# A change to a kernel

A Trainium2 kernel in Tile for eight cores. Each change is traced through the code before it is run; then its result is given, and at the end why.

## The inputs

From the reference program:

~~~python
D_MODEL = 1024
BATCH = 1
SEQ = 512
DEPTH = 2
N_BRANCH = 4
HEAD_DIM = 64
BRANCH_WIDTH = D_MODEL // N_BRANCH
N_HEADS = BRANCH_WIDTH // HEAD_DIM
NORM_EPS = 1e-6
RW_DECAY_LORA = 64
RW_AAA_LORA = 64
RW_GATE_LORA = 128
RW_DECAY_SCALE = 0.606531
RW_LN_EPS = 64e-5
SB_BLOCK = 128
RET_CHUNK = 128
RET_GN_EPS = 1e-5
ROPE_BASE = 10000.0
CONV_WIDTH = 31
CONV_LN_EPS = 1e-5
D_FF = 2816
N_EXPERTS = 8
TOP_K = 2
D_FF_EXPERT = 1408
MOE_BLOCK = 256
RW_IN = 3 * BRANCH_WIDTH + RW_DECAY_LORA + RW_AAA_LORA + RW_GATE_LORA
SB_IN = 3 * BRANCH_WIDTH
RET_IN = 4 * BRANCH_WIDTH
CONV_IN = 2 * BRANCH_WIDTH
N_IN = RW_IN + SB_IN + RET_IN + CONV_IN
MIX_SPLITS = [RW_IN, RW_IN + SB_IN, RW_IN + SB_IN + RET_IN]
RW_SPLITS = [BRANCH_WIDTH, 2 * BRANCH_WIDTH, 3 * BRANCH_WIDTH,
             3 * BRANCH_WIDTH + RW_DECAY_LORA, 3 * BRANCH_WIDTH + RW_DECAY_LORA + RW_AAA_LORA]
kernel_name = "hybrid_rwkv7_stickbreak_retnet_conformer_moe"
~~~

The reference program's inputs, by name, type and shape, before any split over the cores:

~~~text
x: bfloat16 [1, 512, 1024]
norm_mix: bfloat16 [2, 1024]
w_in: bfloat16 [2, 1024, 3328]
rw_mu: bfloat16 [2, 1024]
rw_w0: bfloat16 [2, 256]
rw_w2: bfloat16 [2, 64, 256]
rw_a0: bfloat16 [2, 256]
rw_a2: bfloat16 [2, 64, 256]
rw_g2: bfloat16 [2, 128, 256]
rw_k_k: bfloat16 [2, 256]
rw_k_a: bfloat16 [2, 256]
rw_r_k: bfloat16 [2, 4, 64]
rw_ln_w: bfloat16 [2, 256]
rw_ln_b: bfloat16 [2, 256]
sb_q_norm: bfloat16 [2, 64]
sb_k_norm: bfloat16 [2, 64]
ret_gn: bfloat16 [2, 256]
conv_dw: bfloat16 [2, 31, 256]
conv_b: bfloat16 [2, 256]
conv_ln_w: bfloat16 [2, 256]
conv_ln_b: bfloat16 [2, 256]
w_gate: bfloat16 [2, 4, 1024, 1024]
w_branch: bfloat16 [2, 4, 256, 1024]
w_out: bfloat16 [2, 1024, 1024]
norm_ffn: bfloat16 [2, 1024]
ffn_w1: bfloat16 [1, 1024, 2816]
ffn_w3: bfloat16 [1, 1024, 2816]
ffn_w2: bfloat16 [1, 2816, 1024]
router: bfloat16 [1, 1024, 8]
moe_w1: bfloat16 [1, 8, 1024, 1408]
moe_w3: bfloat16 [1, 8, 1024, 1408]
moe_w2: bfloat16 [1, 8, 1408, 1024]
~~~

## The kernel

This version passes the check below. Parts that the changes do not touch are left out, as marked.

~~~python
import numpy as np
import ml_dtypes
from concourse import mybir
import concourse.bass as bass
BF = mybir.dt.bfloat16
F32 = mybir.dt.float32
AF = mybir.ActivationFunctionType
OP = mybir.AluOpType
ALL = ("core_a", "core_b", "hbm")
GROUPS = [list(range(8))]
S = 512
D = 1024
def input_shard_spec():
    return {
        "w_gate": (None, None, None, ALL),
        "w_branch": (None, None, None, ALL),
        "w_out": (None, None, ALL),
        "ffn_w1": (None, None, ALL),
        "ffn_w3": (None, None, ALL),
        "ffn_w2": (None, ALL, None),
        "moe_w1": (None, ALL, None, None),
        "moe_w3": (None, ALL, None, None),
        "moe_w2": (None, ALL, None, None),
    }
def _consts():
# ... lines 26 to 33 left out
    def bd(n):
        return ((s // n) == (t // n)).astype(np.float32)
# ... lines 36 to 39 left out
    c["dup2"] = np.tile(np.eye(64), (2, 2)).astype(bf)
    c["id4"] = np.tile(np.eye(128), (1, 2)).astype(bf)
# ... lines 42 to 47 left out
    rot = np.concatenate([cs, cs, -sn, sn], 0).astype(np.float32)
# ... lines 49 to 80 left out
    c["iota"] = np.tile(np.arange(192, dtype=np.float32), (128, 1)).astype(bf)
    return c
def kernel(tc, ins, outs):
    nc = tc.nc
    V, A, G, T = nc.vector, nc.scalar, nc.gpsimd, nc.tensor
# ... lines 86 to 94 left out
    with tc.sbuf_pool(name="cst", bufs=1) as CP, tc.sbuf_pool(name="wt", bufs=1) as WP, \
# ... lines 96 to 99 left out
        def ps(shape=(128, 512), dt=F32, tag="po"):
            return (PR if tag == "pr" else PS).tile(list(shape), dt, name="bank_" + tag, tag=tag)
        def pr(shape=(128, 512), dt=F32):
            return ps(shape, dt, "pr")
        gate_to = [None]
        def wload(out, in_):
            d = nc.sync.dma_start(out=out, in_=in_)
            if gate_to[0]:
                tc.add_manual_dep(d.ins, gate_to[0], mybir.DependencyInfo(mybir.DependencyClass.Sync, mybir.DependencyReason.DATA),
                                  reason="after the exchange")
        def load(pool, name, shape, dt, src, tag=None):
            t_ = pool.tile(list(shape), dt, name=name, tag=tag or name, bufs=2 if tag == "wi" else 1)
            wload(t_[:], src)
            return t_
        def cload(name, dt, per_core=False):
            src = cd[name]
            shp = list(src.shape)
            if per_core:
                a = src[bass.ds(pid, 1)]
                return load(CP, "c_" + name, shp[1:], dt, a.rearrange("o p f -> (o p) f"))
            return load(CP, "c_" + name, shp, dt, src[:])
        xt = P.tile([128, 4, D], BF, name="xt", tag="big0")
# ... lines 122 to 124 left out
        identb = cload("ident", BF)
        pcol = {}
        nmb = CP.tile([128, 8], BF, name="nmb")
        nc.sync.dma_start(out=nmb[:], in_=ins["norm_mix"][0].rearrange("(j p) -> p j", p=128))
        for nm in ("norm_mix", "norm_ffn"):
            pcol[nm] = CP.tile([128, 2, 8], F32, name="pf_" + nm)
        V.tensor_copy(pcol["norm_mix"][:, 0], nmb[:])
        onesf = CP.tile([128, 1], F32, name="onesf")
        V.memset(onesf[:], 1.0)
        nhalf = CP.tile([128, 8], F32, name="nhalf")
        V.memset(nhalf[:], -0.5)
        onesb = CP.tile([128, 128], BF, name="onesb")
        V.memset(onesb[:], 1.0)
        w_in = ins["w_in"]
        COLS = [(0, 0, 64), (64, 256, 64), (128, 512, 64), (192, 1280, 64), (576, 2048, 64), (704, 1792, 64),
                (832, 1024, 64), (896, 2560, 64), (960, 1536, 64), (1024, 2304, 64)]
        def load_win_a(l):
            src = w_in[l].rearrange("(j p) c -> p j c", p=128)
            wi = WP.tile([128, 8, 1152], BF, name="wi", tag="wi", bufs=2)
            for dst, so, n in COLS[:2]:
                nc.sync.dma_start(out=wi[:, :, dst:dst + n], in_=src[:, :, bass.ds(h64 + so, n)])
            nc.sync.dma_start(out=wi[:, :, 256:512], in_=src[:, :, 768:1024])
            for dst, so, n in COLS[2:3]:
                nc.sync.dma_start(out=wi[:, :, dst:dst + n], in_=src[:, :, bass.ds(h64 + so, n)])
            return wi
        def load_win_b(l, wi, copy):
            src = w_in[l].rearrange("(j p) c -> p j c", p=128)
            for k, so in ((0, 2816), (1, 3072)):
                nc.sync.dma_start(out=wi[:, :, 1088 + 32 * k:1120 + 32 * k], in_=src[:, :, bass.ds(pid * 32 + so, 32)])
            for dst, so, n in COLS[3:]:
                nc.sync.dma_start(out=wi[:, :, dst:dst + n], in_=src[:, :, bass.ds(h64 + so, n)])
            wc = WP.tile([128, 8, 2, 4, 32], BF, name="wc")
            for s in range(4):
                copy(wc[:, :, :, s, :], wi[:, :, 1088:1152].rearrange("p j (k c) -> p j k c", k=2))
            for base in (576, 704):
                copy(wi[:, :, base + 64:base + 96], wi[:, :, base + 32:base + 64])
                copy(wi[:, :, base + 96:base + 128], wi[:, :, base:base + 32])
            return wc
        def load_merge(l):
            wg = WP.tile([128, 4, 8, 128], BF, name="wg")
            for i in range(4):
                wload(wg[:, i], ins["w_gate"][l, i].rearrange("(j p) c -> p j c", p=128))
            wb = WP.tile([128, 4, 4, 128], BF, name="wb")
            for i, base in ((0, 0), (1, 64), (2, 0), (3, 64)):
                wload(wb[base:base + 64, i], ins["w_branch"][l, i].rearrange("(h p) c -> p h c", p=64))
            wo = WP.tile([128, 8, 128], BF, name="wo")
            wload(wo[:], ins["w_out"][l].rearrange("(j p) c -> p j c", p=128))
            return wg, wb, wo
        def col(name, src, n, dyn=None, dup=False):
            f_ = CP.tile([128, 2], F32, name="pf_" + name)
            a = (src if dyn is None else src[:, bass.ds(dyn, n)]).rearrange("l c -> c l")
            for o in (0, 64)[:1 + dup]:
                nc.gpsimd.dma_start(out=f_[o:o + n, :], in_=a)
            pcol[name] = f_
        def mu_half(dst, off, n, dyn=True):
            mu = ins["rw_mu"]
            src = mu[:, bass.ds(h64g + off, n)] if dyn else mu[:, off:off + n]
            nc.gpsimd.dma_start(out=dst, in_=src.rearrange("l c -> c l"))
        def taps(l):
            for s in range(4):
                st = (30 - s) % 4
                n = 8 if s < 3 else 7
                src = ins["conv_dw"][l][st:31:4, bass.ds(pidg * 32, 32)]
                nc.gpsimd.dma_start(out=pcol["dw"][32 * s:32 * s + 32, l, 8 - n:8], in_=src.rearrange("m c -> c m"))
        def full(nm, l):
            nc.gpsimd.dma_start(out=pcol[nm][:, l], in_=ins[nm][l].rearrange("(j p) -> p j", p=128))
        def load_params_a():
            muf = CP.tile([128, 4, 2], F32, name="muf")
            omu = CP.tile([128, 4, 2], F32, name="omu")
            V.memset(muf[:], 0.0)
            pcol["mu"], pcol["omu"] = muf, omu
            mu_half(muf[0:64, 0, :], 0, 64)
            mu_half(muf[64:128, 0, :], 256, 64)
# ... lines 198 to 202 left out
            for nm in ("rw_w0", "rw_a0"):
                V.tensor_scalar(pcol[nm][0:64], pcol[nm][0:64], 0.5, None, op0=OP.mult)
            ka = CP.tile([64, 2], F32, name="omka")
            V.tensor_scalar(ka[:], pcol["rw_k_a"][0:64], -0.5, 1.0, op0=OP.mult, op1=OP.add)
            V.tensor_scalar(pcol["rw_k_a"][0:64], pcol["rw_k_a"][0:64], 0.5, None, op0=OP.mult)
            pcol["omka"] = ka
        def load_params_b():
            muf, omu = pcol["mu"], pcol["omu"]
            mu_half(muf[0:64, 1, :], 512, 64)
            mu_half(muf[:, 3, :], 896, 128, False)
            for q in (1, 3):
                V.tensor_scalar(omu[:, q], muf[:, q], -1.0, 1.0, op0=OP.mult, op1=OP.add)
            dwf = CP.tile([128, 2, 8], F32, name="dwf")
            V.memset(dwf[:], 0.0)
            pcol["dw"] = dwf
            taps(0)
        def load_params_c():
            col("conv_b", ins["conv_b"], 32, dyn=pidg * 32)
            col("sb_q_norm", ins["sb_q_norm"], 64)
            col("sb_k_norm", ins["sb_k_norm"], 64)
            col("rw_r_k", ins["rw_r_k"].rearrange("l h c -> l (h c)"), 64, dyn=h64g)
            for nm in ("rw_ln_w", "rw_ln_b", "ret_gn"):
                col(nm, ins[nm], 64, dyn=h64g)
            for nm in ("conv_ln_w", "conv_ln_b"):
                f_ = CP.tile([64, 2, 4], F32, name="pf_" + nm)
                for l in range(2):
                    nc.gpsimd.dma_start(out=f_[:, l], in_=ins[nm][l].rearrange("(j p) -> p j", p=64))
                pcol[nm] = f_
        def load_params_d():
            for nm in ("conv_ln_w", "conv_ln_b"):
                G.tensor_scalar(pcol[nm][:], pcol[nm][:], 0.5, None, op0=OP.mult)
        def load_params_e():
            full("norm_ffn", 0)
            full("norm_mix", 1)
            full("norm_ffn", 1)
            taps(1)
        def load_lora(l):
            w2 = WP.tile([128, 64], BF, name="rw2")
            a2 = WP.tile([128, 64], BF, name="ra2")
            g2 = WP.tile([128, 64], BF, name="rg2")
            wload(w2[0:64], ins["rw_w2"][l][:, bass.ds(h64, 64)])
            wload(a2[0:64], ins["rw_a2"][l][:, bass.ds(h64, 64)])
            wload(g2[:], ins["rw_g2"][l][:, bass.ds(h64, 64)])
            return w2, a2, g2
        def allgather(dst, src):
            with tc.collective(replica_groups=GROUPS, shared_outs=[dst[:]], sems=1) as cc:
                (rv,) = cc.sems
                inc = cc.remote_dma_broadcast_einops(dst[:], src[:], remote_sem=rv, repeat="R p f -> S p R f")
                cc.wait_inc(rv, inc, acquire=[dst[:]])
                return cc.triggers[-1].ins
        def alltoall(dst, src):
            with tc.collective(replica_groups=GROUPS, shared_outs=[dst[:]], sems=1) as cc:
                (rv,) = cc.sems
                inc = cc.remote_dma_broadcast_einops(dst[:], src[:], remote_sem=rv, rearrange="R p S f -> S p R f")
                cc.wait_inc(rv, inc, acquire=[dst[:]])
        pows = {}
        def rsqrt_cols(pool, src, n, nm):
            r = pool.tile([128, n], F32, name=nm)
            hi = pool.tile([128, n], BF, name=nm + "h")
            lo = pool.tile([128, n], BF, name=nm + "l")
            pows[nm] = G.tensor_tensor(r[:], src, nhalf[:, 0:n], op=OP.pow).ins
            V.tensor_copy(hi[:], r[:])
            V.tensor_tensor(lo[:], r[:], hi[:], op=OP.subtract)
            return hi, lo
        def bcast(out, parts, i0, n, m):
            for i in range(n):
                for k, r in enumerate(parts):
                    T.matmul(out[:, 128 * i:128 * i + 128], lhsT=r[:, i0 + i:i0 + i + 1].to_broadcast([128, m]), rhs=identb[:],
                             start=(k == 0), stop=(k == len(parts) - 1))
        RB = {"rf": 10, "sf": 4, "b1": 6, "rb": 12}
        def ring(tag, name, shape, dt=F32):
            return (R if tag[0] == "r" else F).tile(list(shape), dt, name=name, tag=tag, bufs=RB[tag])
        def t256(name, dt=F32, p=64, n=256):
            return ring("rf" if dt == F32 else "rb", name, [p, n], dt)
        xown = P.tile([128, S], F32, name="xown")
        hTp = P.tile([128, 8, S + 2], BF, name="hTp")
        V.memset(hTp[:, :, 0:2], 0.0)
        hT = hTp[:, :, 2:S + 2]
        zero1 = CP.tile([128, 1], F32, name="zero1")
        V.memset(zero1[:], 0.0)
        def first_norm():
            ss = P.tile([128, 4], F32, name="ss0")
            rs = P.tile([128, 4], F32, name="rs0")
            junk = P.tile([128, D], BF, name="junk", tag="big1")
            junk2 = P.tile([128, D], BF, name="junk2", tag="hid")
# ... lines 288 to 294 left out
            dg = F.tile([128, 4, 128], BF, name="dg0", tag="b1", bufs=RB["b1"])
            for b in range(4):
                V.tensor_scalar(dg[:, b], identb[:], rs[:, b:b + 1], None, op0=OP.mult)
            for j in range(8):
                p_ = pr() if j % 2 else ps()
                for b in range(4):
                    T.matmul(p_[:, 128 * b:128 * b + 128], lhsT=xt[:, b, 128 * j:128 * j + 128], rhs=dg[:, b], start=True, stop=True)
                if j % 2:
                    A.activation(hT[:, j], p_[:], AF.Copy, scale=pcol["norm_mix"][:, 0, j:j + 1])
                else:
                    V.tensor_scalar(hT[:, j], p_[:], pcol["norm_mix"][:, 0, j:j + 1], None, op0=OP.mult)
            p_ = ps((128, 512), BF)
            xo = P.tile([128, 4, 128], BF, name="xo", tag="send")
            V.tensor_copy(xo[:], xt[:, :, bass.ds(pidv * 128, 128)])
            for b in range(4):
                T.transpose(p_[:, 128 * b:128 * b + 128], xo[:, b], identb[:])
            V.tensor_copy(xown[:], p_[:])
            return pw.ins
        def row_rs(xg, nm):
            ss = P.tile([128, 4], F32, name=nm + "s")
            V.reduce_sum(ss[:], xg[:, :, S:S + 8].rearrange("p r (k b) -> p b r k", k=2), axis=mybir.AxisListType.XY)
            V.tensor_scalar(ss[:], ss[:], 1.0 / D, 1e-6, op0=OP.mult, op1=OP.add)
            rs = P.tile([128, 4], F32, name=nm)
            G.tensor_tensor(rs[:], ss[:], nhalf[:, 0:4], op=OP.pow)
            return rs
        def norm_from(xg, gain):
            rs = row_rs(xg, "nrs")
            rsb = P.tile([128, 4], BF, name="nrsb")
            V.tensor_copy(rsb[:], rs[:])
            xs = P.tile([128, 8, S], BF, name="xg2", tag="big2")
# ... lines 325 to 327 left out
            bcast(pb, (rsb,), 0, 4, 128)
            rr = ring("b1", "rr", [128, S], BF)
            A.activation(rr[:], pb[:], AF.Copy)
            for j in range(8):
                last = V.tensor_tensor(hT[:, j], xs[:, j], rr[:], op=OP.mult)
            return last
        def layer(l):
# ... lines 335 to 339 left out
            send = P.tile([128, S], BF, name="send", tag="send")
            mix = P.tile([128, 5632], BF, name="mix", tag="hid")
            def groupnorm(src, eps, nm, pool, yn, bank):
                st = pool.tile([128, 2, 6], F32, name=nm + "st")
                mv = pool.tile([128, 2, 2], F32, name=nm + "mv")
                rs = pool.tile([128, 2], F32, name=nm + "rs")
                for c in range(2):
                    V.bn_stats(st[:, c], src[:, c])
                for c in range(2):
                    V.bn_aggr(mv[:, c], st[:, c])
                V.tensor_scalar(rs[:], mv[:, :, 1], eps, None, op0=OP.add)
                pows[nm] = G.tensor_tensor(rs[:], rs[:], nhalf[:, 0:2], op=OP.pow).ins
                for c in range(2):
                    V.tensor_scalar(yn[:, c], src[:, c], mv[:, c, 0:1], rs[:, c:c + 1], op0=OP.subtract, op1=OP.mult)
                pT = bank((128, 256), BF)
                for c in range(2):
                    T.transpose(pT[0:64, 128 * c:128 * c + 128], yn[:, c], identb[:])
                return pT
            def projh(c0, m=128):
                p_ = pr()
                for j in range(8):
                    T.matmul(p_[0:m, 0:258], lhsT=wi[:, j, c0:c0 + m], rhs=hTp[:, j, bass.ds(o256, 258)], start=(j == 0), stop=(j == 7))
                return p_
            def proj(c0, m=128):
                p_ = ps()
                for j in range(8):
                    T.matmul(p_[0:m], lhsT=wi[:, j, c0:c0 + m], rhs=hT[:, j], start=(j == 0), stop=(j == 7))
                return p_
            def projq(c0):
                p_ = ps()
                for j in range(8):
                    T.matmul(p_[:, 0:256].rearrange("p (k i) -> p k i", k=4), lhsT=wi[:, j, c0:c0 + 128],
                             rhs=hT[:, j].rearrange("p (k i) -> p k i", k=4)[:, :, bass.ds(o64, 64)], start=(j == 0), stop=(j == 7))
                return p_
            def shifted(p_, n, idx, o):
                e = t256("sh", p=128)
                A.activation(e[0:n], p_[0:n, 2:258], AF.Copy, scale=pcol["omu"][0:n, idx, l:l + 1])
                V.scalar_tensor_tensor(o[0:n], p_[0:n, 1:257], pcol["mu"][0:n, idx, l:l + 1], e[0:n], op0=OP.mult, op1=OP.add)
                return o
            sbx = P.tile([128, 2048], F32, name="sbx", tag="big0")
            mtx = P.tile([128, 4096], BF, name="mtx", tag="big2")
            qs = sbx[0:64, 0:256]
            ks = sbx[0:64, 256:768]
            qn_ = sbx[0:64, 1540:1668].bitcast(BF)
            kn_ = sbx[0:64, 1668:1924].bitcast(BF)
            rk = shifted(projh(0), 128, 0, t256("rk", p=128))
# ... lines 386 to 388 left out
            kk0 = t256("kk0")
            V.tensor_scalar(kk0[:], k_, pcol["rw_k_k"][64:128, l:l + 1], None, op0=OP.mult)
            ksq0 = t256("ksq0")
            A.activation(ksq0[:], k_, AF.Square, scale=pcol["rw_k_k"][64:128, l:l + 1])
            tw = t256("tw", BF)
            A.activation(tw[0:64], wa[0:64], AF.Tanh)
            tw2 = t256("tw2", BF)
            V.tensor_copy(tw2[:], wa[64:128])
# ... lines 397 to 400 left out
            ss1 = R.tile([128, 2], F32, name="ss1")
            V.tensor_scalar(ss1[:], pn1[:, 0:2], 1e-24, None, op0=OP.max)
            vv = shifted(pvv, 64, 1, R.tile([64, 256], BF, name="vv"))
            vb = vv[:]
            gg = shifted(pgg, 128, 3, t256("gg", p=128))
            tg = R.tile([128, 256], BF, name="tg")
            A.activation(tg[:], gg[:], AF.Tanh, scale=0.5)
            rkk1 = rsqrt_cols(R, ss1[:], 2, "rs1")
            pz = pr()
            T.matmul(pz[0:64, 0:256], lhsT=w2t[0:64], rhs=tw[0:64], start=True, stop=True)
            mpz = T.matmul(pz[0:64, 256:512], lhsT=a2t[0:64], rhs=tw2[:], start=True, stop=True)
            lw = t256("lw")
            A.activation(lw[:], pz[0:64, 0:256], AF.Tanh, scale=0.5, bias=pc("rw_w0"))
            ta = t256("ta")
            A.activation(ta[:], pz[0:64, 256:512], AF.Tanh, scale=0.5, bias=pc("rw_a0"))
            V.tensor_scalar(lw[:], lw[:], -0.5 * 0.606531, -0.5 * 0.606531, op0=OP.mult, op1=OP.add)
            L_ = t256("L_")
# ... lines 418 to 424 left out
            Pi = t256("Pi")
            A.activation(Pi[:], L_[:], AF.Exp, scale=-1.0)
            Pp = t256("Pp")
            V.tensor_tensor(Pp[:], L_[:], lw[:], op=OP.subtract)
            exp_last = A.activation(Pp[:], Pp[:], AF.Exp)
            km = t256("km")
            G.tensor_scalar(km[:], ta[:], pc("rw_k_a"), pc("omka"), op0=OP.mult, op1=OP.add)
            kp = t256("kp")
            V.tensor_tensor(kp[:], k_, km[:], op=OP.mult)
            bb = t256("bb")
            V.scalar_tensor_tensor(bb[:], ta[:], 1.0, kk[:], op0=OP.add, op1=OP.mult)
            ar = R.tile([64, 2, 2, 128], BF, name="ar")
            be = t256("be", BF)
            V.tensor_tensor(ar[:, :, 0], v2(kk[:]), v2(Pp[:]), op=OP.mult)
            V.scalar_tensor_tensor(be[:], bb[:], 0.5, Pi[:], op0=OP.mult, op1=OP.mult)
            V.tensor_tensor(ar[:, :, 1], v2(r_), v2(Pc[:]), op=OP.mult)
            ke = t256("ke", BF)
            ke_last = V.tensor_tensor(ke[:], kp[:], Pi[:], op=OP.mult)
            pend = R.tile([64, 2], F32, name="pend")
            last_pool = G.tensor_copy(pend[:], v2(Pc[:])[:, :, 127])
            if l == 0:
                with tc.issue_after(last_pool.ins):
                    load_params_c()
            MT = mtx[:, 0:1024].rearrange("p (c q t) -> p c q t", c=2, q=4)
            xm = mtx[:, 1024:2048].rearrange("p (q c t) -> p q c t", q=4, c=2)
            tok = mtx[:, 2048:2560].rearrange("p (c q t) -> p c q t", c=2, q=4)
            pX = pr((128, 2, 128))
            for c in range(2):
                cs = slice(128 * c, 128 * c + 128)
                T.matmul(pX[:, c], lhsT=ar[:, c, 0], rhs=be[:, cs], start=True, stop=True)
            b2 = lambda nm: ring("rb", nm, [128, 2, 128], BF)
            b2c = lambda a, n=128: a.unsqueeze(1).to_broadcast([128, 2, n])
            pB, pK = pr(), pr()
            for p_, lh in ((pB, be), (pK, ke)):
                for c in range(2):
                    T.matmul(p_[:, 256 * c:256 * c + 256], lhsT=lh[:, 128 * c:128 * c + 128], rhs=ar[:, c].rearrange("p a t -> p (a t)"),
# ... lines 461 to 472 left out
            for c in range(2):
                cs = slice(128 * c, 128 * c + 128)
                for q, src in enumerate((ar[:, c, 0], vb[:, cs], ke[:, cs], be[:, cs])):
                    T.transpose(ptA[:, c, q], src, identb[0:64, 0:64])
            A.activation(tok[:, :, 0:3], ptA[:, :, 0:3], AF.Copy)
            A.activation(tok[:, :, 3], ptA[:, :, 3], AF.Copy, scale=-1.0)
            def mm2(lhs, rhs):
                p_ = pr((128, 2, 128))
                for c in range(2):
                    last_mm[0] = T.matmul(p_[:, c], lhsT=lhs[:, c], rhs=rhs[:, c], start=True, stop=True)
                return p_
            last_mm = [None]
            for q in range(3):
# ... lines 486 to 491 left out
                if q < 2:
                    A.activation(Xn[:], pn[:], AF.Copy)
                    A.activation(Xtn[:], pnt[:], AF.Copy)
                    X, Xt = Xn, Xtn
                if q == 0:
                    for q2 in range(1, 4):
                        V.tensor_tensor(xm[:, q2], pX[:], invm[:, q2].unsqueeze(1).to_broadcast([128, 2, 128]), op=OP.mult)
                p2, p1 = mm2(Yn, Tti), mm2(Tti, Yn)
                Ti, Tti = b2(f"Ti{q + 1}"), b2(f"Tti{q + 1}")
                V.tensor_copy(Tti[:], p2[:])
                A.activation(Ti[:], p1[:], AF.Copy)
                if q == 0:
                    pnv = pr((128, 2, 64))
# ... lines 505 to 507 left out
                    V.tensor_copy(anv[:, :, 0:64], tok[:, :, 0])
                    A.activation(anv[:, :, 64:128], pnv[:], AF.Copy)
            neu = last_mm[0].ins
            for q in range(1, 4):
                pq = mm2(xm[:, q], Tti)
                Q = b2("Q")
                A.activation(Q[:], pq[:], AF.Copy)
                p2 = mm2(Ti, Q)
                Ttn = b2(f"Ttm{q}")
# ... lines 517 to 529 left out
            phi = R.tile([64, 2, 64], BF, name="phi")
            V.tensor_tensor(phi[:], pf[0:64], v2(id4[0:64])[:, :, 0:64], op=OP.add)
            st1f = R.tile([64, 64], F32, name="st1f")
            st1 = R.tile([64, 64], BF, name="st1")
            se = R.tile([64, 64], BF, name="se")
# ... lines 535 to 544 left out
            pa_, pb_ = ps(), ps()
            with tc.issue_after(mpz.ins):
                for k, p_ in ((1, pb_), (0, pa_)):
                    for j in range(8):
                        T.matmul(p_[:], lhsT=wc[:, j, k].rearrange("p s c -> p (s c)"), rhs=hT[:, j], start=(j == 0), stop=(j == 7))
            th = ring("b1", "cth", [128, S], BF)
            with tc.issue_after(exp_last.ins):
                A.activation(th[:], pb_[:], AF.Tanh, scale=0.5)
            u0 = ring("b1", "u0", [128, S], BF)
            with tc.issue_after(ke_last.ins):
                V.scalar_tensor_tensor(u0[:], th[:], 1.0, pa_[:], op0=OP.add, op1=OP.mult)
            u4 = F.tile([128, 32 + S], BF, name="u4")
            dwl = F.tile([128, 8, 32], BF, name="dwl")
            with tc.issue_after(last_pool.ins):
                G.memset(u4[:, 0:36], 0.0)
                for m in range(8):
                    G.tensor_scalar(dwl[:, m], sel4[:], pcol["dw"][:, l, 7 - m:8 - m], None, op0=OP.mult)
                for s in range(4):
                    G.tensor_copy(u4[32 * s:32 * s + 32, 32 + s:32 + S], u0[32 * s:32 * s + 32, 0:S - s])
            pcv = ps()
            with tc.issue_after(neu):
                for m in range(8):
                    T.matmul(pcv[0:32], lhsT=dwl[:, m], rhs=u4[:, 32 - 4 * m:32 - 4 * m + S], start=(m == 0), stop=(m == 7))
            cw = ring("b1", "cw", [32, S], BF)
            A.activation(cw[:], pcv[0:32], AF.Identity, scale=0.5, bias=pcol["conv_b"][0:32, l:l + 1])
            pcw = ps((128, 8, 32), BF)
            for s in range(8):
                T.transpose(pcw[0:64, s], cw[:, 64 * s:64 * s + 64], identb[0:32, 0:32])
            cu = F.tile([64, 8, 32], BF, name="cu")
            V.tensor_copy(cu[:], pcw[0:64])
            cr = F.tile([64, 8, 32], BF, name="cr")
            alltoall(cr, cu)
            sg = R.tile([64, 8, 64], BF, name="sg")
# ... lines 578 to 581 left out
            E = R.tile([64, 2, 128], BF, name="E")
            V.tensor_tensor(E[:], pe[0:64], ar[:, :, 1], op=OP.add)
            V.tensor_scalar(tg[:], tg[:], 0.5, 0.5, op0=OP.mult, op1=OP.add)
            rkk = t256("rkk", BF)
            V.scalar_tensor_tensor(rkk[:], r_, pc("rw_r_k"), kp[:], op0=OP.mult, op1=OP.mult)
            pbg = pr()
            T.matmul(pbg[0:64, 0:256], lhsT=onesb[0:64, 0:64], rhs=rkk[:], start=True, stop=True)
# ... lines 589 to 591 left out
            gate = t256("gate", BF)
            A.activation(gate[:], pbg[0:64, 256:512], AF.Copy)
            glw = t256("glw")
            A.activation(glw[:], pbg[0:64, 256:512], AF.Copy, scale=pc("rw_ln_w"))
            s0 = R.tile([64, 64], BF, name="s0")
            s0_in = V.tensor_scalar(s0[:], sg[:, bass.ds((pidv // 2) * 2, 1), :].rearrange("p o k -> p (o k)"), flag[:], None, op0=OP.mult)
            pows["s0"] = s0_in.ins
            psC = pr((128, 64))
            T.matmul(psC[0:64], lhsT=phi[:, 0], rhs=s0[:], start=True, stop=True)
            s1 = R.tile([64, 64], BF, name="s1")
# ... lines 602 to 607 left out
            bg = t256("bg")
            V.scalar_tensor_tensor(bg[:], bon[:], pc("rw_ln_b"), gate[:], op0=OP.add, op1=OP.mult)
            pyT = groupnorm(py, 64e-5, "gy", R, ring("rb", "gy", [128, 2, 64], BF), pr)
            V.tensor_tensor(glw[:], pyT[0:64, 0:256], glw[:], op=OP.mult)
            V.tensor_tensor(send[0:64, 0:256], glw[:], bg[:], op=OP.add)
            rgt = ring("b1", "rgt", [64, 256], BF)
            pqg = projq(832)
            psk = proj(192, 64)
            qsq = ring("b1", "qsq", [64, 256], BF)
            A.activation(qsq[:], pqg[0:64, 0:256], AF.Square)
            ksq = ring("b1", "ksq", [64, 512], BF)
            A.activation(ksq[:], psk[0:64], AF.Square)
            A.activation(qs, pqg[0:64, 0:256], AF.Copy, scale=pc("sb_q_norm"))
            A.activation(rgt[:], pqg[64:128, 0:256], AF.Copy)
            A.activation(ks, psk[0:64], AF.Copy, scale=pc("sb_k_norm"))
            pn2 = ps((128, 8))
            for c in range(2):
                T.matmul(pn2[:, c:c + 1], lhsT=qsq[:, 128 * c:128 * c + 128], rhs=onesb[0:64, 0:1], start=True, stop=True)
            for c in range(4):
                T.matmul(pn2[:, 2 + c:3 + c], lhsT=ksq[:, 128 * c:128 * c + 128], rhs=onesb[0:64, 0:1], start=True, stop=True)
            ss2 = F.tile([128, 6], F32, name="ss2")
            V.tensor_scalar(ss2[:], pn2[:, 0:6], 1.0 / 64, 1e-6, op0=OP.mult, op1=OP.add)
            with tc.issue_after(sg_sent):
                rqk = rsqrt_cols(F, ss2[:], 6, "rs2")
            if l == 0:
                load_params_d()
            cst = R.tile([64, 6], F32, name="cst")
            cmv = R.tile([64, 2], F32, name="cmv")
            crf = cr[:].rearrange("p r c -> p (r c)")
            V.bn_stats(cst[:], crf)
            V.bn_aggr(cmv[:], cst[:])
            crs = R.tile([64, 1], F32, name="crs")
            V.tensor_scalar(crs[:], cmv[:, 1:2], 1e-5, None, op0=OP.add)
            with tc.issue_after(pows["rs2"]):
                G.tensor_tensor(crs[:], crs[:], nhalf[0:64, 0:1], op=OP.pow)
            prq = projq(704)
            rq2 = ring("b1", "rq2", [128, 256], BF)
            V.tensor_tensor(rq2[:], prq[:, 0:256], rotq[:], op=OP.mult)
            prs = ps()
            T.matmul(prs[:, 0:256], lhsT=dup2[:], rhs=rq2[:], start=True, stop=True)
            rq = ring("b1", "rq", [128, 256], BF)
            A.activation(rq[:], prs[:, 0:256], AF.Copy)
            prk = proj(576)
            rkr = ring("b1", "rkr", [128, S], BF)
            with tc.issue_after(s0_in.ins):
                V.tensor_tensor(rkr[:], prk[:], rot[:], op=OP.mult)
            pqb = ps()
            bcast(pqb[0:64], rqk, 0, 2, 64)
            V.tensor_tensor(qn_, qs, pqb[0:64, 0:256], op=OP.mult)
            pkb2 = ps()
            bcast(pkb2[0:64], rqk, 2, 4, 64)
            V.tensor_tensor(kn_, ks, pkb2[0:64], op=OP.mult)
            C = sbx[:, 768:1538]
            V.memset(C[:, 256:257], 1.0)
            V.memset(C[:, 769:770], 1.0)
            om = mix[:, 0:1536].bitcast(F32)
            at = mix[:, 1536:2304]
            for q, (o, n, co) in enumerate(((0, 256, 0), (256, 512, 257))):
                p_ = ps()
                T.matmul(p_[:, 0:n], lhsT=qn_[:, 128 * q:128 * q + 128], rhs=kn_[:, 0:n], start=True, stop=False)
                T.matmul(p_[:, 0:n], lhsT=identb[:], rhs=sbneg[:, o:o + n], start=False, stop=True)
                A.activation(om[:, o:o + n], p_[:, 0:n], AF.Tanh, scale=0.0625)
                with tc.issue_after(s0_in.ins):
                    V.tensor_scalar(om[:, o:o + n], om[:, o:o + n], -0.5, 0.5, op0=OP.mult, op1=OP.add)
                V.tensor_tensor_scan(C[:, co:co + n][:, ::-1], om[:, o:o + n][:, ::-1], zero1[:].to_broadcast([128, n]), 1.0, op0=OP.mult, op1=OP.add)
                V.tensor_tensor(at[:, o:o + n], C[:, co + 1:co + n + 1], C[:, co:co + n], op=OP.subtract)
            pvt = ps((128, 4, 128))
            for b in range(4):
                for j in range(8):
                    T.matmul(pvt[:, b], lhsT=hT[:, j, 128 * b:128 * b + 128], rhs=wi[:, j, 960:1088], start=(j == 0), stop=(j == 7))
            vt = mix[:, 3072:3584].rearrange("p (b c) -> p b c", b=4)
            A.activation(vt, pvt[:], AF.Copy)
            qoff = [0, 0, 128, 128]
            coff = [0, 256, 512, 640]
            qn = [256, 256, 128, 128]
            rs_ = mix[:, 2304:3072]
            for js, o, n in (((0, 1), 0, 512), ((2, 3), 512, 256)):
                p_ = ps()
                for j in js:
                    T.matmul(p_[:, coff[j] % 512:coff[j] % 512 + qn[j]], lhsT=rkr[:, 128 * j:128 * j + 128], rhs=rq[:, qoff[j]:256], start=True, stop=True)
                V.tensor_tensor(rs_[:, o:o + n], p_[:, 0:n], retd[:, o:o + n], op=OP.mult)
            pro = ps((128, 2, 64))
            for j in range(4):
                T.matmul(pro[:, 1], lhsT=rs_[:, coff[j] + qn[j] - 128:coff[j] + qn[j]], rhs=vt[:, j, 64:128], start=(j == 0), stop=(j == 3))
            for j in range(2):
                T.matmul(pro[:, 0], lhsT=rs_[:, coff[j]:coff[j] + 128], rhs=vt[:, j, 64:128], start=(j == 0), stop=(j == 1))
            cn = ring("b1", "cn", [64, 256], BF)
            V.tensor_scalar(cn[:], crf, cmv[:, 0:1], crs[:], op0=OP.subtract, op1=OP.mult)
            pct = ps((128, 4, 64), BF)
            for q in range(4):
                T.transpose(pct[0:64, q], cn[:, 64 * q:64 * q + 64], identb[0:64, 0:64])
            cht = ring("sf", "cht", [64, 2, 4, 64])
            ch, cth = cht[:, 0], cht[:, 1]
            V.tensor_tensor(ch, pct[0:64], pcol["conv_ln_w"][:, l].unsqueeze(2).to_broadcast([64, 4, 64]), op=OP.mult)
            V.tensor_tensor(ch, ch, pcol["conv_ln_b"][:, l].unsqueeze(2).to_broadcast([64, 4, 64]), op=OP.add)
            A.activation(cth, ch, AF.Tanh)
            V.scalar_tensor_tensor(send[64:128, 256:512].rearrange("p (q f) -> p q f", q=4), cth, 1.0, ch, op0=OP.add, op1=OP.mult)
            ptt = ps((128, 6, 128), BF)
            for j in range(6):
                T.transpose(ptt[:, j], at[:, 128 * j:128 * j + 128], identb[:])
            att = F.tile([128, 6, 128], BF, name="att")
            A.activation(att[:], ptt[:], AF.Copy)
            pso = ps()
            for q, js in ((0, (0, 1)), (1, (2, 3, 4, 5))):
                for j in js:
                    T.matmul(pso[0:64, 128 * q:128 * q + 128], lhsT=vt[:, j - js[0], 0:64], rhs=att[:, j], start=(j == js[0]), stop=(j == js[-1]))
            A.activation(send[64:128, 0:256], pso[0:64, 0:256], AF.Copy)
            tgt = ring("b1", "tgt", [64, 256], BF)
            A.activation(tgt[:], rgt[:], AF.Tanh, scale=0.5)
            V.scalar_tensor_tensor(tgt[:], tgt[:], 1.0, rgt[:], op0=OP.add, op1=OP.mult)
            V.tensor_scalar(tgt[:], tgt[:], pc("ret_gn"), 0.5, op0=OP.mult, op1=OP.mult)
            prT = groupnorm(pro, 1e-5, "gr", F, ring("b1", "gr", [128, 2, 64], BF), ps)
            V.tensor_tensor(send[0:64, 256:512], prT[0:64, 0:256], tgt[:], op=OP.mult)
            if l == 0:
                with tc.issue_after(pows["gy"]):
                    load_params_e()
            gts = []
            for i in range(4):
                p_ = PG.tile([128, 512], F32, name="bank_g", tag="pg")
                for j in range(8):
                    T.matmul(p_[:], lhsT=wg[:, i, j], rhs=hT[:, j], start=(j == 0), stop=(j == 7))
                g_ = mix[:, 3584 + 512 * i:4096 + 512 * i]
                A.activation(g_, p_[:], AF.Tanh, scale=0.5)
                gts.append(g_)
            rb = P.tile([128, 8, S], BF, name="rb", tag="big1")
            allgather(rb, send)
            mg = []
            for i in range(4):
                p_ = ps()
                pv_ = p_[:].rearrange("p (k b i) -> p b k i", k=4, b=2)
                for h in range(4):
# ... lines 739 to 747 left out
                    else:
                        T.matmul(p_[:].rearrange("p (s i) -> p s i", s=8), lhsT=wb[64:128, 3, h],
                                 rhs=rb[64:128, :, 256 + 64 * h:320 + 64 * h], start=(h == 0), stop=(h == 3))
                m_ = ring("sf", f"mg{i}", [128, S])
                V.scalar_tensor_tensor(m_[:], gts[i][:], 1.0, p_[:], op0=OP.add, op1=OP.mult)
                mg.append(m_)
            V.tensor_tensor(mg[0][:], mg[0][:], mg[1][:], op=OP.add)
            G.tensor_tensor(mg[2][:], mg[2][:], mg[3][:], op=OP.add)
            mb = ring("b1", "mb", [128, S], BF)
            V.tensor_tensor(mb[:], mg[0][:], mg[2][:], op=OP.add)
            rm = P.tile([128, 8, S], BF, name="rm", tag="big0")
# ... lines 759 to 763 left out
        def send_x(final=False):
            n = S if final else S + 8
            xb = P.tile([128, S + 8], BF, name="xb")
            if not final:
                sq = ring("b1", "xsq", [128, S], BF)
                A.activation(sq[:], xown[:], AF.Square)
                p_ = pr((128, 4))
# ... lines 771 to 773 left out
            if not final:
                V.tensor_copy(xb[:, S:S + 4], p_[:])
                V.tensor_tensor(xb[:, S + 4:S + 8], p_[:], xb[:, S:S + 4], op=OP.subtract)
            xg = P.tile([128, 8, n], BF, name="xg", tag="big0")
            allgather(xg, xb[:, 0:n])
            return xg
        def ffn(w1, w3, w2, nf):
            nt = (nf + 127) // 128
            hid = P.tile([128, nt, S], BF, name="hid", tag="hid")
            for f in range(nt):
                m = min(128, nf - 128 * f)
                p1, p3 = ps(), ps()
                for j in range(8):
                    T.matmul(p1[0:m], lhsT=w1[:, j, 128 * f:128 * f + m], rhs=hT[:, j], start=(j == 0), stop=(j == 7))
                for j in range(8):
                    T.matmul(p3[0:m], lhsT=w3[:, j, 128 * f:128 * f + m], rhs=hT[:, j], start=(j == 0), stop=(j == 7))
                th = ring("sf", "fth", [128, S])
                A.activation(th[0:m], p1[0:m], AF.Tanh, scale=0.5)
                V.scalar_tensor_tensor(th[0:m], th[0:m], 1.0, p1[0:m], op0=OP.add, op1=OP.mult)
                V.tensor_tensor(hid[0:m, f], th[0:m], p3[0:m], op=OP.mult)
            sx = P.tile([128, 8, S], BF, name="sx", tag="big1")
            for c in range(8):
# ... lines 796 to 799 left out
                if c % 2:
                    A.activation(sx[:, c], p_[:], AF.Copy)
                else:
                    V.tensor_copy(sx[:, c], p_[:])
            rx = P.tile([128, 8, S], BF, name="rx", tag="big2")
            alltoall(rx, sx)
            p_ = ps()
            for r in range(8):
                T.matmul(p_[:], lhsT=identb[:], rhs=rx[:, r], start=(r == 0), stop=(r == 7))
            V.scalar_tensor_tensor(xown[:], p_[:], 0.5, xown[:], op0=OP.mult, op1=OP.add)
        CAP = 192
        def moe(xg, rt2, w1, w3, w2):
            xtok = P.tile([128, 4, D], BF, name="xtok", tag="big1")
# ... lines 813 to 825 left out
            t4 = lambda nm, dt=F32: P.tile([128, 4], dt, name=nm)
            t48 = lambda nm: P.tile([128, 4, 8], F32, name=nm)
# ... lines 828 to 851 left out
            cnt = P.tile([128, 1], mybir.dt.int32, name="cnt")
# ... lines 853 to 861 left out
            sx = P.tile([128, 8, S], BF, name="sx", tag="big0")
            gain = pcol["norm_ffn"]
            def experts(s0, n, first):
                nt = 11
                hid = P.tile([128, 5632], BF, name="mhid", tag="hid")
# ... lines 867 to 869 left out
                xy = P.tile([128, 4096], BF, name="mxy", tag="big2")
                Xg = xy[:, 0:8 * n].rearrange("p (j c) -> p j c", j=8)
                Y = xy[:, 2048:4096].rearrange("p (t c) -> p t c", t=2)
                pos_ = pos
                if s0:
                    pos_ = P.tile([128, 4], F32, name="pos_")
# ... lines 876 to 930 left out
            rx = P.tile([128, 8, S], BF, name="rx", tag="big2")
# ... lines 932 to 937 left out
        wi = load_win_a(0)
# ... lines 939 to 949 left out
        rot = cload("rot", F32)
        rotq = cload("rotq", F32, True)
        retd = cload("retd", BF, True)
        flag = cload("flag", F32, True)
        sel4 = CP.tile([128, 32], F32, name="sel4")
# ... lines 955 to 962 left out
        fw = WP.tile([128, 8704], BF, name="fw", tag="mw1")
# ... lines 964 to 971 left out
        wi = load_win_a(1)
# ... lines 973 to 989 left out
        rtf = CP.tile([128, 8, 8], F32, name="rtf")
        rt2 = CP.tile([128, 8, 16], BF, name="rt2")
# ... lines 992 to 997 left out
        ot = P.tile([128, 4, D], BF, name="ot", tag="big1")
# ... lines 999 to 1008 left out
~~~

## The check

Each version is built for the chip and then run in the instruction-level simulator with its race detector on. The run must end, and the outputs must be finite and agree with the reference within bounds. A version can fail by a data race, a semaphore race, a deadlock, NaN or inf, wrong values, a read of memory that it has not written, or a refusal by the build. The simulator fills memory that was never written with NaN and refuses most reads of bytes that still belong to an earlier tile. Tile gives a tile its slot at its first write; tiles of one tag take their slots in the order in which the code first writes them, while other ready work may be reordered; a deadlock over slots is found when the kernel is built.

## Change 1, to the kernel above

~~~diff
--- before.py
+++ after.py
@@ -229,8 +229,8 @@
                     nc.gpsimd.dma_start(out=f_[:, l], in_=ins[nm][l].rearrange("(j p) -> p j", p=64))
                 pcol[nm] = f_
         def load_params_d():
-            for nm in ("conv_ln_w", "conv_ln_b"):
-                G.tensor_scalar(pcol[nm][:], pcol[nm][:], 0.5, None, op0=OP.mult)
+            for nm in ("conv_ln_w", "conv_ln_b", "ret_gn"):
+                G.tensor_scalar(pcol[nm][0:64], pcol[nm][0:64], 0.5, None, op0=OP.mult)
         def load_params_e():
             full("norm_ffn", 0)
             full("norm_mix", 1)
@@ -445,6 +445,7 @@
             if l == 0:
                 with tc.issue_after(last_pool.ins):
                     load_params_c()
+                    load_params_d()
             MT = mtx[:, 0:1024].rearrange("p (c q t) -> p c q t", c=2, q=4)
             xm = mtx[:, 1024:2048].rearrange("p (q c t) -> p q c t", q=4, c=2)
             tok = mtx[:, 2048:2560].rearrange("p (c q t) -> p c q t", c=2, q=4)
@@ -618,8 +619,20 @@
             ksq = ring("b1", "ksq", [64, 512], BF)
             A.activation(ksq[:], psk[0:64], AF.Square)
             A.activation(qs, pqg[0:64, 0:256], AF.Copy, scale=pc("sb_q_norm"))
-            A.activation(rgt[:], pqg[64:128, 0:256], AF.Copy)
+            A.activation(rgt[:], pqg[64:128, 0:256], AF.Copy, scale=pc("ret_gn"))
+            tgt = ring("b1", "tgt", [64, 256], BF)
+            A.activation(tgt[:], pqg[64:128, 0:256], AF.Tanh, scale=0.5)
+            V.scalar_tensor_tensor(tgt[:], tgt[:], 1.0, rgt[:], op0=OP.add, op1=OP.mult)
             A.activation(ks, psk[0:64], AF.Copy, scale=pc("sb_k_norm"))
+            prq = projq(704)
+            pvt = ps((128, 4, 128))
+            for b in range(4):
+                for j in range(8):
+                    T.matmul(pvt[:, b], lhsT=hT[:, j, 128 * b:128 * b + 128], rhs=wi[:, j, 960:1088], start=(j == 0), stop=(j == 7))
+            vt = mix[:, 3072:3584].rearrange("p (b c) -> p b c", b=4)
+            A.activation(vt, pvt[:], AF.Copy)
+            rq2 = ring("b1", "rq2", [128, 256], BF)
+            V.tensor_tensor(rq2[:], prq[:, 0:256], rotq[:], op=OP.mult)
             pn2 = ps((128, 8))
             for c in range(2):
                 T.matmul(pn2[:, c:c + 1], lhsT=qsq[:, 128 * c:128 * c + 128], rhs=onesb[0:64, 0:1], start=True, stop=True)
@@ -629,8 +642,6 @@
             V.tensor_scalar(ss2[:], pn2[:, 0:6], 1.0 / 64, 1e-6, op0=OP.mult, op1=OP.add)
             with tc.issue_after(sg_sent):
                 rqk = rsqrt_cols(F, ss2[:], 6, "rs2")
-            if l == 0:
-                load_params_d()
             cst = R.tile([64, 6], F32, name="cst")
             cmv = R.tile([64, 2], F32, name="cmv")
             crf = cr[:].rearrange("p r c -> p (r c)")
@@ -640,23 +651,31 @@
             V.tensor_scalar(crs[:], cmv[:, 1:2], 1e-5, None, op0=OP.add)
             with tc.issue_after(pows["rs2"]):
                 G.tensor_tensor(crs[:], crs[:], nhalf[0:64, 0:1], op=OP.pow)
-            prq = projq(704)
-            rq2 = ring("b1", "rq2", [128, 256], BF)
-            V.tensor_tensor(rq2[:], prq[:, 0:256], rotq[:], op=OP.mult)
             prs = ps()
             T.matmul(prs[:, 0:256], lhsT=dup2[:], rhs=rq2[:], start=True, stop=True)
             rq = ring("b1", "rq", [128, 256], BF)
             A.activation(rq[:], prs[:, 0:256], AF.Copy)
             prk = proj(576)
             rkr = ring("b1", "rkr", [128, S], BF)
-            with tc.issue_after(s0_in.ins):
-                V.tensor_tensor(rkr[:], prk[:], rot[:], op=OP.mult)
+            V.tensor_tensor(rkr[:], prk[:], rot[:], op=OP.mult)
             pqb = ps()
             bcast(pqb[0:64], rqk, 0, 2, 64)
-            V.tensor_tensor(qn_, qs, pqb[0:64, 0:256], op=OP.mult)
+            with tc.issue_after(s0_in.ins):
+                V.tensor_tensor(qn_, qs, pqb[0:64, 0:256], op=OP.mult)
             pkb2 = ps()
             bcast(pkb2[0:64], rqk, 2, 4, 64)
             V.tensor_tensor(kn_, ks, pkb2[0:64], op=OP.mult)
+            cn = ring("b1", "cn", [64, 256], BF)
+            V.tensor_scalar(cn[:], crf, cmv[:, 0:1], crs[:], op0=OP.subtract, op1=OP.mult)
+            pct = ps((128, 4, 64), BF)
+            for q in range(4):
+                T.transpose(pct[0:64, q], cn[:, 64 * q:64 * q + 64], identb[0:64, 0:64])
+            cht = ring("sf", "cht", [64, 2, 4, 64])
+            ch, cth = cht[:, 0], cht[:, 1]
+            V.tensor_tensor(ch, pct[0:64], pcol["conv_ln_w"][:, l].unsqueeze(2).to_broadcast([64, 4, 64]), op=OP.mult)
+            V.tensor_tensor(ch, ch, pcol["conv_ln_b"][:, l].unsqueeze(2).to_broadcast([64, 4, 64]), op=OP.add)
+            A.activation(cth, ch, AF.Tanh)
+            V.scalar_tensor_tensor(send[64:128, 256:512].rearrange("p (q f) -> p q f", q=4), cth, 1.0, ch, op0=OP.add, op1=OP.mult)
             C = sbx[:, 768:1538]
             V.memset(C[:, 256:257], 1.0)
             V.memset(C[:, 769:770], 1.0)
@@ -671,12 +690,6 @@
                     V.tensor_scalar(om[:, o:o + n], om[:, o:o + n], -0.5, 0.5, op0=OP.mult, op1=OP.add)
                 V.tensor_tensor_scan(C[:, co:co + n][:, ::-1], om[:, o:o + n][:, ::-1], zero1[:].to_broadcast([128, n]), 1.0, op0=OP.mult, op1=OP.add)
                 V.tensor_tensor(at[:, o:o + n], C[:, co + 1:co + n + 1], C[:, co:co + n], op=OP.subtract)
-            pvt = ps((128, 4, 128))
-            for b in range(4):
-                for j in range(8):
-                    T.matmul(pvt[:, b], lhsT=hT[:, j, 128 * b:128 * b + 128], rhs=wi[:, j, 960:1088], start=(j == 0), stop=(j == 7))
-            vt = mix[:, 3072:3584].rearrange("p (b c) -> p b c", b=4)
-            A.activation(vt, pvt[:], AF.Copy)
             qoff = [0, 0, 128, 128]
             coff = [0, 256, 512, 640]
             qn = [256, 256, 128, 128]
@@ -691,17 +704,6 @@
                 T.matmul(pro[:, 1], lhsT=rs_[:, coff[j] + qn[j] - 128:coff[j] + qn[j]], rhs=vt[:, j, 64:128], start=(j == 0), stop=(j == 3))
             for j in range(2):
                 T.matmul(pro[:, 0], lhsT=rs_[:, coff[j]:coff[j] + 128], rhs=vt[:, j, 64:128], start=(j == 0), stop=(j == 1))
-            cn = ring("b1", "cn", [64, 256], BF)
-            V.tensor_scalar(cn[:], crf, cmv[:, 0:1], crs[:], op0=OP.subtract, op1=OP.mult)
-            pct = ps((128, 4, 64), BF)
-            for q in range(4):
-                T.transpose(pct[0:64, q], cn[:, 64 * q:64 * q + 64], identb[0:64, 0:64])
-            cht = ring("sf", "cht", [64, 2, 4, 64])
-            ch, cth = cht[:, 0], cht[:, 1]
-            V.tensor_tensor(ch, pct[0:64], pcol["conv_ln_w"][:, l].unsqueeze(2).to_broadcast([64, 4, 64]), op=OP.mult)
-            V.tensor_tensor(ch, ch, pcol["conv_ln_b"][:, l].unsqueeze(2).to_broadcast([64, 4, 64]), op=OP.add)
-            A.activation(cth, ch, AF.Tanh)
-            V.scalar_tensor_tensor(send[64:128, 256:512].rearrange("p (q f) -> p q f", q=4), cth, 1.0, ch, op0=OP.add, op1=OP.mult)
             ptt = ps((128, 6, 128), BF)
             for j in range(6):
                 T.transpose(ptt[:, j], at[:, 128 * j:128 * j + 128], identb[:])
@@ -712,10 +714,6 @@
                 for j in js:
                     T.matmul(pso[0:64, 128 * q:128 * q + 128], lhsT=vt[:, j - js[0], 0:64], rhs=att[:, j], start=(j == js[0]), stop=(j == js[-1]))
             A.activation(send[64:128, 0:256], pso[0:64, 0:256], AF.Copy)
-            tgt = ring("b1", "tgt", [64, 256], BF)
-            A.activation(tgt[:], rgt[:], AF.Tanh, scale=0.5)
-            V.scalar_tensor_tensor(tgt[:], tgt[:], 1.0, rgt[:], op0=OP.add, op1=OP.mult)
-            V.tensor_scalar(tgt[:], tgt[:], pc("ret_gn"), 0.5, op0=OP.mult, op1=OP.mult)
             prT = groupnorm(pro, 1e-5, "gr", F, ring("b1", "gr", [128, 2, 64], BF), ps)
             V.tensor_tensor(send[0:64, 256:512], prT[0:64, 0:256], tgt[:], op=OP.mult)
             if l == 0:
~~~

### Trace

**Step 1. Hunks in order.**
- H1: `load_params_d` slices `[0:64]` and adds `"ret_gn"` to the tiles that Pool halves.
- H2: at `l == 0`, `load_params_d()` runs directly after `load_params_c()` inside `issue_after(last_pool.ins)`.
- H3: `rgt` is evacuated with `scale=pc("ret_gn")`. `tgt` (tag b1) is formed from PSUM at once. `prq`, `pvt` (tag po), `vt` (mix 3072:3584) and `rq2` (b1) move up.
- H4: the old `load_params_d()` call goes.
- H5: the old `prq`/`rq2` go. The `s0_in` edge moves from `rkr` to `qn_`. The conv block (`cn` b1, `pct` po, `cht` sf, `send[64:128, 256:512]`) moves before `C`.
- H6, H7, H8: the old `pvt`/`vt`, conv and `tgt` blocks go, with the separate `ret_gn` multiply.

**Step 2. Shapes in `load_params_d`.** The conv tiles are `[64, 2, 4]`, so `[0:64]` is the whole tile. `col("ret_gn")` allocates `[128, 2]` and writes only `f_[o:o + n, :]` with o = 0, n = 64. Would the scaling read unwritten rows 64..127? The slice `[0:64]` closes that. The operands are SBUF fp32 on Pool, so the no-PSUM rule is kept.

**Step 3. Order of the scaling.** The DMAs of `load_params_c` are traced first, then the three Pool multiplies on the same tiles. Tile records the write-then-write dependency and waits for the DMAs. Pool may stall there. Could the stall hold the DMA itself? Its `dma_start` calls are traced earlier, and the multiplies depend on them, so the issue comes first. The later Pool work (`u4`, `dwl`, `pow`) is only delayed. Both layers' columns are scaled once, because the call is under `if l == 0`. No second call remains after H4.

**Step 4. Arithmetic of the gate.** Before, with g = `pqg[64:128]`: tgt = (tanh(g/2)+1)·g·gn·0.5. After: rgt = g·(0.5·gn), and `tgt` = (tanh(g/2)+1)·rgt. The tanh reads `pqg` itself, not the scaled `rgt`, so its argument is unscaled. The products agree except for bf16 rounding. `pc("ret_gn")` is the only printed reader of that tile, so halving it affects nothing else printed. The conv parameters are still halved before `ch` reads them.

**Step 5. Operands of the new ACTIVATE.** Input is PSUM partitions 64..127, scale is an SBUF column as used by the old 64-row `tgt`, output is SBUF 0..63. Does the differing start partition break a rule? The `pc` definition is among the left-out lines, but it was already applied to `tgt[:]` of 64 rows. The equal-start check in the Trainium skill's "VectorE: DVE Perf Modes" page names Vector instructions and compares SBUF inputs only. Here there is one SBUF input, on ScalarE. For an ACTIVATE with a PSUM stream and an SBUF scale in another quadrant the Trainium skill does not say; this keeps some doubt. The move from rows 64..127 to rows 0..63 itself was made by the old `rgt` line. The Vector `scalar_tensor_tensor` reads `tgt` and `rgt`, both starting at row 0.

**Step 6. Ring b1, six slots.** First-write order from the conv branch on: cth, u0, cw, qsq, ksq, rgt, tgt, rq2, rq, rkr, cn, gr, mb. `rgt` is declared before `qsq` but first written after `ksq`.
- tgt is the seventh: it can take cth's slot, released by the `u0` operation.
- rq2 can take u0's (readers: the `u4` copies) and rq cw's (reader: the `pcw` transposes); rkr and cn can take two of the three that qsq, ksq (readers: the `pn2` matmuls) and rgt leave.
- gr can take the third; rgt's last reader is the early `tgt` operation.

`tgt` now lives until `send[0:64, 256:512]`, after gr is written. Do the live tiles exceed six? tgt, rq2, rq, rkr, cn, gr are exactly six even with none released, so gr does not need tgt's slot. mb is next, and tgt's last reader precedes it in code. No release is waited on that lies behind the waiting write, so no slot cycle forms.

**Step 7. Ring sf and the po banks.** `cht` remains the first sf tile of this stretch, with mg0..mg3 later; four slots are enough because cht's last reader now comes even earlier. For po the slot count is left out. The new order is pqg, psk, prq, pvt, pn2, prs, prk. Is any reader of an earlier bank placed behind a later bank's writer? `pqg` is read by qsq, qs, rgt, tgt; `psk` by ksq, ks: all precede `projq(704)`. `prq`'s reader `rq2` comes after the `pvt` matmuls in code but does not depend on them, so two banks need not coexist. `p1, p3 = ps(), ps()` in `ffn`, whose first reader follows both chains, makes at least two likely. `pn2` follows the readers of both. `pct` is read by `ch` before the next `ps()`.

**Step 8. `vt` in mix.** It is now mix's first printed write in the layer, hence may fix the slot of tag `hid`. The tile order within the tag is unchanged. Columns 3072:3584 are disjoint from om (0:1536), at (1536:2304), rs_ (2304:3072) and the gates (from 3584). The readers of `vt`, `pro` and `pso`, remain later. Its input `hT` is ready, since `projq` and `proj` already read it; for its columns of `wi` Tile waits for their loads.

The `pvt` groups fill one bank one after another, each complete before the next `start`. The PSUM page says a `first_mm` clears bits and not data, so finished columns keep their values.

**Step 9. Conv block moved.** `cn` reads `crf`, `cmv` and `crs`, all produced in the preceding lines; `crs` passes through the Pool `pow` under `issue_after(pows["rs2"])`, also earlier. `send[64:128, 256:512]` is disjoint from the other three quarters, and `allgather(rb, send)` still follows all four.

**Step 10. The `s0_in` edge.** Removing it from `rkr` frees a Vector multiply of `prk` and `rot`; neither comes from s0, and the data semaphores remain. On `qn_` the edge points back to an already traced Vector instruction, so it closes no loop. Could a remote wait now sit ahead of the local send that peers need? The s0 chain has its own send (`sg_sent`) traced earlier, and the `cr` wait follows its own `alltoall`. All cores run one order, so no core withholds a send behind a peer's wait.

**Step 11. Weighing.** No step leads to a failure. The riskiest new access is the early halving and reading of `ret_gn`; the `[0:64]` slice after `load_params_c()` closes it. The longest new lifetime, `tgt` in b1, closes on the count of six. The remaining doubts are the unstated ScalarE scale-quadrant case and the left-out lines. The forecast is that the version passes.

Verdict before the run: it passes the check (chance of passing: 86 in 100).

### Result

The version passed the check.

## Why change 1 passed

A near version read memory that it had not written, or went out of bounds:

~~~text
concourse.bass_interp.WorkerFailure: Worker process crashed during simulation: 1 (exit code 1), 2 (exit code 1), 3 (exit code 1), 4 (exit code 1), 5 (exit code 1), 6 (exit code 1), 7 (exit code 1), 8 (exit code 1)
Worker 1 raised RuntimeError: Attempt to read data for sbuf tensor pf_ret_gn_461 (id: 97) accessed memory that's partially uninitialized
(The other workers' errors are in this exception's `raised`, and on stderr.)
~~~

From that version to this one:

~~~diff
--- before.py
+++ after.py
@@ -231,5 +231,5 @@
         def load_params_d():
             for nm in ("conv_ln_w", "conv_ln_b", "ret_gn"):
-                G.tensor_scalar(pcol[nm][:], pcol[nm][:], 0.5, None, op0=OP.mult)
+                G.tensor_scalar(pcol[nm][0:64], pcol[nm][0:64], 0.5, None, op0=OP.mult)
         def load_params_e():
             full("norm_ffn", 0)
~~~

The place where this could most easily break is the addition of `"ret_gn"` to the loop in `load_params_d`. The other two names are `[64, 2, 4]` tiles, filled by DMA on all 64 rows. `ret_gn` comes from `col`, which allocates `[128, 2]` and, without `dup`, writes only `f_[o:o + n, :]` with o = 0 and n = 64. Rows 64 to 127 are never written.

The near version ran `pcol[nm][:]` over all 128 rows. Its message names `pf_ret_gn_461` and "partially uninitialized" memory, which fits those rows. The only line that differs is the slice `[0:64]`, which keeps the read on written rows. The deciding rule, that a read of unwritten bytes by a multiply such as this one is refused, comes from the check's own text and the message.

Order also holds: `load_params_d()` follows `load_params_c()`, so Tile's tracked dependency puts the multiply after the DMA. The gate's arithmetic is unchanged: the halved gain enters `rgt` through `scale=pc("ret_gn")`, while the tanh reads `pqg` unscaled. Rounding to bf16 falls elsewhere, within the bounds.

The pass does not settle anything about a chip.

The trace in hindsight. Step 2 decided it: `[128, 2]` allocated, 64 rows written, the slice `[0:64]` closing the read. The near version's message confirms that this was the real risk. The recount of b1 holds: six slots, `tgt` seventh in order, `gr` twelfth. Step 5 rested on a `pc` definition that is left out, step 7 on a bank count inferred from `ffn`, and step 10 on `sg_sent`, whose definition is left out; its closing argument about one order on all cores was reasoning, not a printed line. The pass settles for the simulator that the ScalarE scale on row 0 with PSUM rows 64 to 127 is accepted; a chip was not run.

To carry over. When a parameter tile joins a loop that processes whole tiles, compare its allocated rows with the rows its loader writes; here `col` without `dup` filled 64 of 128.
